# A change to a kernel

A Trainium2 kernel in Tile. Each change is traced through the code before it is run; then its result is given, and at the end why.

## The inputs

From the reference program:

~~~python
D_MODEL = 1024
BATCH = 1
SEQ = 1024
DEPTH = 2
N_MIXERS = 2
N_A_LAYERS = (DEPTH + 1) // 2
N_B_LAYERS = DEPTH // 2
DN_HEADS = 8
DN_HEAD_DIM = 128
DN_KEY = DN_HEADS * DN_HEAD_DIM
DN_VAL = DN_HEADS * DN_HEAD_DIM
DN_QKV = 2 * DN_KEY + DN_VAL
DN_IN = DN_QKV + DN_VAL + 2 * DN_HEADS
DN_CONV = 4
DN_CHUNK = 64
CF_CH = D_MODEL
CF_KERNEL = 31
FF_DIM = 4 * D_MODEL
ALPHA = (2.0 * DEPTH) ** 0.25
BETA_INIT = (8.0 * DEPTH) ** -0.25
N_MOD = 6
LN_EPS = 1e-5
RMS_EPS = 1e-6
L2_EPS = 1e-6
kernel_name = "hybrid_gdn_conformer_deepnorm_adaln"
_drawn_inputs = setup_inputs
def setup_inputs(seed: int = 0) -> dict:
    key = jax.random.key(seed)
    ks = jax.random.split(key, 24)
    nrm = jax.random.normal
    f32 = jnp.float32
    x = nrm(ks[0], (BATCH, SEQ, D_MODEL), f32)
    c = nrm(ks[1], (BATCH, D_MODEL), f32)
    ada_w = nrm(ks[2], (DEPTH, D_MODEL, N_MOD * D_MODEL), f32) * (0.1 * D_MODEL ** -0.5)
    ada_b = nrm(ks[3], (DEPTH, N_MOD * D_MODEL), f32) * 0.01
    ln_g = 1.0 + 0.01 * nrm(ks[4], (DEPTH, 2, D_MODEL), f32)
    ln_b = 0.01 * nrm(ks[5], (DEPTH, 2, D_MODEL), f32)
    dn_w_in = nrm(ks[6], (N_A_LAYERS, D_MODEL, DN_IN), f32) * D_MODEL ** -0.5
    dn_conv_w = nrm(ks[7], (N_A_LAYERS, DN_CONV, DN_QKV), f32) * DN_CONV ** -0.5
    dn_a_log = jnp.log(jax.random.uniform(ks[8], (N_A_LAYERS, DN_HEADS), f32, 1.0, 16.0))
    dt = jnp.exp(jax.random.uniform(ks[9], (N_A_LAYERS, DN_HEADS), f32, float(np.log(1e-3)), float(np.log(1e-1))))
    dn_dt_bias = dt + jnp.log(-jnp.expm1(-dt))
    dn_norm_w = 1.0 + 0.01 * nrm(ks[10], (N_A_LAYERS, DN_HEAD_DIM), f32)
    dn_w_out = nrm(ks[11], (N_A_LAYERS, DN_VAL, D_MODEL), f32) * (BETA_INIT * DN_VAL ** -0.5)
    cf_w_in = nrm(ks[12], (N_B_LAYERS, D_MODEL, 2 * CF_CH), f32) * D_MODEL ** -0.5
    cf_dw_w = nrm(ks[13], (N_B_LAYERS, CF_KERNEL, CF_CH), f32) * CF_KERNEL ** -0.5
    cf_dw_b = 0.01 * nrm(ks[14], (N_B_LAYERS, CF_CH), f32)
    cf_ln_g = 1.0 + 0.01 * nrm(ks[15], (N_B_LAYERS, CF_CH), f32)
    cf_ln_b = 0.01 * nrm(ks[16], (N_B_LAYERS, CF_CH), f32)
    cf_w_out = nrm(ks[17], (N_B_LAYERS, CF_CH, D_MODEL), f32) * (BETA_INIT * CF_CH ** -0.5)
    ff_w1 = nrm(ks[18], (DEPTH, D_MODEL, FF_DIM), f32) * D_MODEL ** -0.5
    ff_w2 = nrm(ks[19], (DEPTH, FF_DIM, D_MODEL), f32) * (BETA_INIT * FF_DIM ** -0.5)
    return {"x": x, "c": c, "ada_w": ada_w, "ada_b": ada_b, "ln_g": ln_g, "ln_b": ln_b,
            "dn_w_in": dn_w_in, "dn_conv_w": dn_conv_w, "dn_a_log": dn_a_log,
            "dn_dt_bias": dn_dt_bias, "dn_norm_w": dn_norm_w, "dn_w_out": dn_w_out,
            "cf_w_in": cf_w_in, "cf_dw_w": cf_dw_w, "cf_dw_b": cf_dw_b, "cf_ln_g": cf_ln_g,
            "cf_ln_b": cf_ln_b, "cf_w_out": cf_w_out, "ff_w1": ff_w1, "ff_w2": ff_w2}
def setup_inputs(seed=0):
    import zlib
    import numpy as np
    out = dict(_drawn_inputs(seed))
    spreads = {}
    factors = {'ada_b': 4.273,
     'ln_g': 2.77,
     'dn_norm_w': 36.327,
     'cf_dw_b': 8.0,
     'cf_ln_g': 64.0,
     'cf_ln_b': 64.0,
     'ln_b': 6.63}
    for name, (base, spread) in spreads.items():
        noise = np.random.default_rng([zlib.crc32(name.encode()), seed]).standard_normal(out[name].shape)
        drawn = base * np.exp(spread * noise) if base else spread * noise
        out[name] = __import__('jax').numpy.asarray(drawn.astype(out[name].dtype))
    for name, factor in factors.items():
        out[name] = (out[name] * factor).astype(out[name].dtype)
    return out
~~~

## The kernel

This version passes the check below. Parts that the changes do not touch are left out, as marked.

~~~python
from contextlib import ExitStack
import numpy as np
import concourse.bass as bass
import concourse.tile as tile
from concourse import mybir
from concourse._compat import with_exitstack
F32 = mybir.dt.float32
F32R = mybir.dt.float32r
AF = mybir.ActivationFunctionType
ALU = mybir.AluOpType
PSUM = bass.MemoryType.PSUM
DRAM = bass.MemoryType.DRAM
P = 128
D = 1024
S = 1024
KT = D // P
HALF = 512
NH = 8
NCH = S // P
NC2 = NCH // 2
CONV = 4
CFK = 31
FF = 4096
ALPHA = 4.0 ** 0.25
LN_EPS = 1e-5
RMS_EPS = 1e-6
L2_EPS = 1e-6
NB = 16
SKEW0 = 2
SKEW1 = 6
C_ADAB = 0
C_LNG = C_ADAB + 96
C_LNB = C_LNG + 32
C_CONV = C_LNB + 32
C_NORM = C_CONV + 96
C_DW = C_NORM + 1
C_DWB = C_DW + 8 * CFK
C_CG = C_DWB + 8
C_CB = C_CG + 8
NCOLS = C_CB + 8
K_ID = 0
K_TRI = 1
K_STR = 2
K_LOW = 3
NCONST = 4
CONSTW = NCONST * P + NB * NB + 8
_mark = lambda s: None
@with_exitstack
def tile_hybrid(ctx, tc, xT, c, adaT, cols, rows, gates, w_gate, w_first, w_dn, w_dno, w_cf, w_cfo,
                w_1, w_2, consts, out):
    nc = tc.nc
    ve, sc, te, gp = nc.vector, nc.scalar, nc.tensor, nc.gpsimd
    uid = [0]
    def nm(s):
        uid[0] += 1
        return f"{s}_{uid[0]}"
    class Bufs:
        def __init__(self, name, **tags):
            self.stack = ExitStack()
            self.pool, self.tags = self.stack.enter_context(tc.tile_pool(name=name, bufs=1)), tags
        def __call__(self, tag, n=HALF, dt=F32, p=P):
            return self.pool.tile([p, n] if isinstance(n, int) else [p] + n, dt, name=nm(tag), tag=tag,
                                  bufs=self.tags.get(tag, 1))
        def close(self):
            self.stack.close()
    cb = Bufs("const")
    hb = Bufs("act", tz=3, lo=20)
    wb = Bufs("weights", raw=3, whi=2, wlo=2)
    sm = Bufs("small", st=2, mv=2, rs=2, nb=2, ssn=2, nk=2, br2=6, eq=6, gl=6, ss=3, Rt=2, vt=2)
    dr = ctx.enter_context(tc.tile_pool(name="dr", bufs=1, space=DRAM))
    pstack = ExitStack()
    banks = {}
    def psum_phase(**tags):
        pstack.close()
        banks["pool"] = pstack.enter_context(tc.tile_pool(name=nm("psum"), bufs=1, space=PSUM))
# ... lines 76 to 82 stand in the diff
        return slice(hf * HALF, (hf + 1) * HALF)
    mod = [[cb(f"mod{l}_{j}", KT) for j in range(6)] for l in range(2)]
    condb = cb("condb", D)
    def raw_tile(ap):
        raw = wb("raw", 1024)
        nc.sync.dma_start(raw, ap)
        return raw
    def ada(l, j, k):
        raw = raw_tile(adaT[l, j * KT + k])
        ve.tensor_tensor_reduce(out=raw, in0=raw, in1=condb, op0=ALU.mult, op1=ALU.add,
                                scale=1.0, scalar=0.0, accum_out=mod[l][j][:, k:k + 1])
        a = C_ADAB + l * 48 + j * KT + k
        m = mod[l][j][:, k:k + 1]
        ve.scalar_tensor_tensor(m, m, 1.0 if j in (1, 2, 4, 5) else 0.0, col[:, a:a + 1], op0=ALU.add, op1=ALU.add)
    ada_left = [(l, j, k) for l, j in ((0, 2), (0, 3), (0, 4), (0, 5), (1, 0), (1, 1), (1, 2), (1, 3), (1, 4), (1, 5))
                for k in range(KT)]
    def ada_some(n):
        for _ in range(min(n, len(ada_left))):
            ada(*ada_left.pop(0))
    def load_w(ap):
        raw = raw_tile(ap)
        hi = wb("whi", 1024, F32R)
        sc.copy(hi, raw)
        lo = wb("wlo", 1024, F32R)
        ve.tensor_tensor(lo, raw, hi.bitcast(F32), op=ALU.subtract)
        return hi, lo
    def mm3(ps, w, off, acts, first=True, last=True):
        n = len(acts)
        for i, (ah, al) in enumerate(acts):
            s_ = slice(off + i * P, off + (i + 1) * P)
            te.matmul(ps, lhsT=w[0][:, s_], rhs=ah, start=(first and i == 0), stop=False)
            te.matmul(ps, lhsT=w[0][:, s_], rhs=al, start=False, stop=False)
            te.matmul(ps, lhsT=w[1][:, s_], rhs=ah, start=False, stop=(last and i == n - 1))
    H = [[None] * KT, [None] * KT]
    AX = [[None] * KT, [None] * KT]
    def ax_tile(k, hf):
        return hb(f"ax{k}_{hf}")
    def lo_of(lo, x32, hi):
        ve.tensor_tensor(lo, x32, hi.bitcast(F32), op=ALU.subtract)
    def put_h(k, hf, hi_op, x32):
        hi, lo = hb(f"hh{k}_{hf}", dt=F32R), hb("lo", dt=F32R)
        hi_op(hi)
        lo_of(lo, x32, hi)
        H[hf][k] = (hi, lo)
    def power(o, i, e):
# ... lines 128 to 133 stand in the diff
    col = cb("col", NCOLS)
    nc.sync.dma_start(col, cols)
    def h0(k, hf):
        t = hb("tz")
        nc.sync.dma_start(t, xT[k][:, half_of(hf)])
        s_, b_ = mod[0][1][:, k:k + 1], mod[0][0][:, k:k + 1]
# ... lines 140 to 146 stand in the diff
        h0(k, 0)
        w = load_w(w_first[k])
        for n, ps in enumerate(first):
            mm3(ps, w, n * P, [H[0][k]], k == 0, k == KT - 1)
    kcl = cb("kcl", CONSTW)
    nc.sync.dma_start(kcl, consts)
    kc = kcl[:, 0:NCONST * P].rearrange("p (n m) -> p n m", m=P)
    low16 = kc[:, K_LOW, :]
    eye = kcl[:, NCONST * P:NCONST * P + NB * NB]
    blk_mask = kcl[:, NCONST * P + NB * NB:]
    gate_c = cb("gate_c", [2, NH])
    nc.sync.dma_start(gate_c, gates.rearrange("(o a) h -> o a h", o=1).broadcast_to([P, 2, NH]))
    ident = kc[:, K_ID, :]
    ones = cb("ones", 1)
    gp.memset(ones, 1.0)
    expo = {}
    for e in (0.5, -0.5):
# ... lines 164 to 172 stand in the diff
    hist = dp("hist", [24, CONV - 1])
    gp.memset(hist, 0.0)
    states = [dp(f"S{h}", P) for h in range(NH)]
    beta, gam, negam, kdec, gdr = {}, {}, {}, {}, {}
    def v3(t):
        return t.rearrange("p (c m) -> p c m", m=P)
    def bc_col(t2d):
        return t2d.unsqueeze(2).broadcast_to(VC)
    def flat(t):
        return t.rearrange("p h c -> p (h c)")
    def token_gates(hf):
        if hf == 0:
            ps = first[0]
        else:
            gw = load_w(w_gate)
            ps = bank("pd")
# ... lines 189 to 194 stand in the diff
        gv = gps[:, 0:64].rearrange("p (c t h) -> p t h c", t=2, h=NH)
        def tile_(name):
            return dp(f"{name}{hf}", [NH, NC2])
# ... lines 198 to 217 stand in the diff
        te.matmul(ps[:, n:2 * n], lhsT=kc[:, K_STR, :], rhs=flat(gcol), start=True, stop=True)
        gm, ng, kd = [tile_(x) for x in ("gam", "negam", "kdec")]
        ve.tensor_copy(flat(gm), ps[:, 0:n])
# ... lines 221 to 226 stand in the diff
        ve.tensor_copy(grow, ps[0:n, 0:P])
# ... lines 228 to 241 stand in the diff
        if hf == 0:
            gp.tensor_copy(hist[:, nt, :], pre[:, HALF:])
        a = db(tag)
        b_ = C_CONV + nt * CONV
        sc.activation(a, ps, AF.Copy, scale=col[:, b_ + 3:b_ + 4])
        for j in range(3):
# ... lines 248 to 267 stand in the diff
        br2 = sm("br2", NC2)
        ve.reciprocal(br2, ssn[:, 0, :])
# ... lines 270 to 285 stand in the diff
            te.matmul(g[:, blk(j)], lhsT=k[:, blk(j)], rhs=k[:, blk(j)], start=True, stop=True)
# ... lines 287 to 311 stand in the diff
            t = T[:, 0:i + 1, i + 1:]
# ... lines 313 to 353 stand in the diff
                              start=True, stop=True)
# ... lines 355 to 363 stand in the diff
            ch = hf * NC2 + j
            cs = blk(j)
            if ch == 0:
                Rt = vn[:, cs]
            else:
                pp = bank("ps")
# ... lines 370 to 430 stand in the diff
    lb = Bufs("ln", tl=2)
    def ln_stats(r, tt):
        st = sm("st", [2, 6])
        pss = []
        for g in range(2):
            ps = bank("pp")
            for j in range(4):
                te.transpose(ps[:, blk(j)], r[g * 4 + j][:, blk(tt)], ident)
            ve.bn_stats(st[:, g, :], ps)
            pss.append(ps)
        mv = sm("mv", 2)
        ve.bn_aggr(mv, st)
        rs = sm("rs", 1)
        gp.tensor_scalar(rs, mv[:, 1:2], LN_EPS, None, op0=ALU.add)
        power(rs, rs, -0.5)
        nb = sm("nb", 1)
        ve.scalar_tensor_tensor(nb, mv[:, 0:1], -1.0, rs, op0=ALU.mult, op1=ALU.mult)
        return mv, rs, nb, pss
    def ln_tok(r, tt):
        _, rs, nb, pss = ln_stats(r, tt)
        xn = [hb("lo"), hb("lo")]
        for g in range(2):
            sc.activation(xn[g], pss[g], AF.Identity, bias=nb, scale=rs)
        return xn
    def ln_back(r, evac):
        xs = [ln_tok(r, tt) for tt in range(4)]
        for k in range(KT):
            ps = bank("ps")
            for tt in range(4):
                te.transpose(ps[:, blk(tt)], xs[tt][k // 4][:, blk(k % 4)], ident)
            evac(k, ps)
    def mod_cols(l, which):
        a = (l * 2 + which) * KT
        g, b = col[:, C_LNG + a:C_LNG + a + KT], col[:, C_LNB + a:C_LNB + a + KT]
        shift, scale = (mod[l][3], mod[l][4]) if which == 0 else (mod[l + 1][0], mod[l + 1][1])
        o = cb(f"lnc{l}_{which}", [4, KT])
        ve.tensor_mul(o[:, 0], g, scale)
        ve.tensor_mul(o[:, 1], b, scale)
        ve.tensor_add(o[:, 1], o[:, 1], shift)
        ve.tensor_scalar(o[:, 2], g, ALPHA, None, op0=ALU.mult)
        ve.tensor_scalar(o[:, 3], b, ALPHA, None, op0=ALU.mult)
        return o
    def ln_mod(hf, o):
        r = list(AX[hf])
        def evac(k, ps):
            sg, sb, ag, ab = [o[:, i, k:k + 1] for i in range(4)]
            h32 = lb("tl")
            ve.tensor_scalar(h32, ps, sg, sb, op0=ALU.mult, op1=ALU.add)
            put_h(k, hf, lambda hi: sc.activation(hi, ps, AF.Identity, bias=sb, scale=sg), h32)
# ... lines 480 to 492 stand in the diff
        for f in range(4):
            w = load_w(w_1[l, ci * 4 + f])
            ada_some(per)
            for hf in halves:
                ps = bank("pd")
                mm3(ps, w, 0, H[hf])
                r = hb("tz")
                sc.activation(r, ps, AF.Relu)
                s_ = mb("ts")
                hi, lo = mb("xh", dt=F32R), mb("xl", dt=F32R)
                sc.activation(hi, r, AF.Square)
                if len(halves) == 1:
                    sc.activation(s_, r, AF.Square)
                else:
                    ve.scalar_tensor_tensor(s_, ps, 0.0, r, op0=ALU.max, op1=ALU.mult)
                lo_of(lo, s_, hi)
                hid[hf].append((hi, lo))
        return hid
    def mlp_down(l, ci, hid, per=0):
        _mark(f'm{l}_dn{tuple(hid)}')
        for dp_ in range(KT // 2):
            w = load_w(w_2[l, ci, dp_])
            if dp_ % 2:
                ada_some(per)
            for j in range(2):
                for hf in hid:
                    ps = bank("pd")
                    mm3(ps, w, j * 512, hid[hf])
                    resid(ps, dp_ * 2 + j, hf, mod[l][5])
# ... lines 522 to 538 stand in the diff
    for ci in range(1, SKEW0):
        mlp(mb, 0, ci, 0, 1, per=2)
    mb.close()
    mb = Bufs("cf", xh=4, xl=4, ts=2, cv=10, u=5)
    CV = [[None] * KT, [None] * KT]
    chist = cb("chist", [KT, CFK - 1])
    gp.memset(chist, 0.0)
    def cf_in(hf, ct):
        _mark(f'cfin{hf}')
        wv, wg = load_w(w_cf[ct]), load_w(w_cf[KT + ct])
        pv, pg = bank("pd"), bank("pd")
        mm3(pv, wv, 0, H[hf])
        mm3(pg, wg, 0, H[hf])
        sg = hb("tz")
        sc.activation(sg, pg, AF.Sigmoid)
        u = mb("u", HALF + CFK - 1)
        gp.tensor_copy(u[:, 0:CFK - 1], chist[:, ct, :])
        ve.tensor_tensor(u[:, CFK - 1:], pv, sg, op=ALU.mult)
        if hf == 0:
            gp.tensor_copy(chist[:, ct, :], u[:, HALF:])
        _mark(f'conv{hf}')
        at = tc.cur_priority
        tc.cur_priority = at + 4000
        cv = mb("cv")
        b_ = C_DW + ct * CFK
        sc.activation(cv, u[:, CFK - 1:], AF.Identity, bias=col[:, C_DWB + ct:C_DWB + ct + 1],
                      scale=col[:, b_ + CFK - 1:b_ + CFK])
        for j in range(CFK - 1):
            ve.scalar_tensor_tensor(cv, u[:, j:j + HALF], col[:, b_ + j:b_ + j + 1], cv, op0=ALU.mult, op1=ALU.add)
        tc.cur_priority = at
        CV[hf][ct] = cv
    def ln_silu(hf):
        _mark(f'lncf{hf}')
        def evac(k, ps):
            s_ = lb("tl")
            sc.activation(s_, ps, AF.Silu, bias=col[:, C_CB + k:C_CB + k + 1], scale=col[:, C_CG + k:C_CG + k + 1])
            put_h(k, hf, lambda hi: sc.copy(hi, s_), s_)
        ln_back(CV[hf], evac)
    def cf_out(hf):
        _mark(f'cfo{hf}')
        out_proj(w_cfo, mod[1][2], hf)
        _mark(f'ln10_{hf}')
        ln_mod(hf, o10)
    def ln01(hf):
        _mark(f'ln01_{hf}')
        ln_mod(hf, o01)
    def pieces(l, ci, hf):
        h_ = {}
        def up():
            h_.update(mlp_up(mb, l, ci, (hf,)))
        return [up, lambda: mlp_down(l, ci, h_)]
    for ci in range(SKEW0, 8):
        mlp(mb, 0, ci, 0, per=1)
    ada_some(100)
    o01, o10 = mod_cols(0, 1), mod_cols(1, 0)
    ln01(0)
    fill = [p_ for ci in range(SKEW0, 8) for p_ in pieces(0, ci, 1)]
    for p_ in fill[:2]:
        p_()
    fill = fill[2:]
    cf_in(0, 0)
    for ct in range(1, KT):
        cf_in(0, ct)
        fill.pop(0)()
    while len(fill) > 2:
        fill.pop(0)()
    ln_silu(0)
    for p_ in fill:
        p_()
    ln01(1)
    cf_out(0)
    fill = [p_ for ci in range(SKEW1) for p_ in pieces(1, ci, 0)]
    for ct in range(4):
        cf_in(1, ct)
    for ct in range(4, KT):
        fill.pop(0)()
        cf_in(1, ct)
    while len(fill) > 3:
        fill.pop(0)()
    ln_silu(1)
    fill.pop(0)()
    cf_out(1)
    fill.pop(0)()
    fill.pop(0)()
# ... lines 623 to 625 left out
    mb = Bufs("mlp1", xh=8, xl=8, ts=2)
# ... lines 627 to 630 left out
    for i in range(2):
        for g in range(2):
            nc.sync.dma_start(rw[i][g], rows[i:i + 1, half_of(g)].broadcast_to([P, HALF]))
    def ln_last(hf, tt):
        _mark(f'fin{hf}')
        mv, rs, nb, pss = ln_stats(AX[hf], tt)
        t0 = (hf * 4 + tt) * P
        xn = [hb("lo"), hb("lo")]
        ve.scalar_tensor_tensor(xn[0], pss[0], mv[:, 0:1], rw[0][0], op0=ALU.subtract, op1=ALU.mult)
        sc.activation(xn[1], pss[1], AF.Identity, bias=nb, scale=rs)
        ve.scalar_tensor_tensor(xn[0], xn[0], rs, rw[1][0], op0=ALU.mult, op1=ALU.add)
        gp.tensor_tensor(xn[1], xn[1], rw[0][1], op=ALU.mult)
        gp.tensor_tensor(xn[1], xn[1], rw[1][1], op=ALU.add)
        for g in range(2):
            nc.sync.dma_start(out[t0:t0 + P, half_of(g)], xn[g])
# ... lines 646 to 648 left out
    for q in range(2):
        qs = slice(q * 256, (q + 1) * 256)
        _mark('m1_last')
        for dp_ in range(KT // 2):
            w = load_w(w_2[1, 7, dp_])
            for j in range(2):
                ps = bank("pd")
                k = dp_ * 2 + j
                mm3(ps[:, 0:256], w, j * 512, [(a[:, qs], b[:, qs]) for a, b in hid[1]])
                ve.scalar_tensor_tensor(AX[1][k][:, qs], ps[:, 0:256], mod[1][5][:, k:k + 1], AX[1][k][:, qs],
                                        op0=ALU.mult, op1=ALU.add)
# ... lines 660 to 664 left out
    for b in (sm, wb, hb, cb):
# ... lines 666 to 669 left out
def _cols(v):
    return v.reshape(-1, P).T
def _consts():
    i = np.arange(P)
    r, c_ = i[:, None], i[None, :]
    m = [r == c_, r <= c_, r > c_, ((r // NB) % 2 == 1) & (c_ // NB == r // NB - 1),
         np.broadcast_to(np.eye(NB).reshape(1, -1), (P, NB * NB)), r // NB == np.arange(8)[None, :]]
    return np.concatenate([a.astype(np.float32) for a in m], axis=1)
def layout(x, c, ada_w, ada_b, ln_g, ln_b, dn_w_in, dn_conv_w, dn_a_log, dn_dt_bias,
           dn_norm_w, dn_w_out, cf_w_in, cf_dw_w, cf_dw_b, cf_ln_g, cf_ln_b, cf_w_out, ff_w1, ff_w2):
    cols = np.concatenate([
# ... lines 681 to 683 left out
        cf_dw_w[0].reshape(CFK, KT, P).transpose(2, 1, 0).reshape(P, KT * CFK),
# ... lines 685 to 687 left out
    return {
        "xT": x[0].T.reshape(KT, P, S),
# ... lines 690 to 693 left out
        "gates": np.stack([dn_a_log[0], dn_dt_bias[0]]),
        "w_gate": _wtiles(wg)[0],
        "w_first": np.concatenate([wg] + [dn_w_in[0][:, n * P:(n + 1) * P] for n in (8, 0, 16, 9, 1, 17, 10)],
                                  axis=1).reshape(KT, P, 1024),
        "w_dn": _wtiles(dn_w_in[0][:, :4096]),
        "w_dno": _wtiles(dn_w_out[0]),
# ... lines 700 to 705 left out
def kernel(**inputs):
# ... lines 707 to 711 left out
    for name, a in layout(**{k: np.asarray(v) for k, v in inputs.items()}).items():
        a = np.ascontiguousarray(a)
        arrays[f"in_{name}_dram"] = a
        args.append(nc.dram_tensor(f"in_{name}_dram", a.shape, mybir.dt.from_np(a.dtype), kind="ExternalInput").ap())
    args.append(nc.dram_tensor("out_0_dram", (S, D), F32, kind="ExternalOutput").ap())
# ... lines 717 to 720 left out
~~~

## The check

Each version is built for the chip and then run in the instruction-level simulator with its race detector on. The run must end, and the outputs must be finite and agree with the reference within bounds. A version can fail by a data race, a semaphore race, a deadlock, NaN or inf, wrong values, a read of memory that it has not written, or a refusal by the build. The simulator fills memory that was never written with NaN and refuses most reads of bytes that still belong to an earlier tile. Tile gives a tile its slot at its first write; tiles of one tag take their slots in the order in which the code first writes them, while other ready work may be reordered; a deadlock over slots is found when the kernel is built.

## Change 1, to the kernel above

~~~diff
--- before.py
+++ after.py
@@ -76,7 +76,7 @@
         banks.update(tags)
     def bank(tag):
         return banks["pool"].tile([P, HALF], F32, name=nm(tag), tag=tag, bufs=banks[tag])
-    psum_phase(pd=2, pp=2, pi0=1, pi1=1, ps=2)
+    psum_phase(pd=2, pp=2, pi=2, ps=2)
     def blk(j):
         return slice(j * P, (j + 1) * P)
     def half_of(hf):
@@ -128,6 +128,26 @@
         gp.tensor_tensor(o, i, expo[e][:, 0:i.shape[1]], op=ALU.pow)
     def resid(ps, k, hf, g):
         ve.scalar_tensor_tensor(AX[hf][k], ps, g[:, k:k + 1], AX[hf][k], op0=ALU.mult, op1=ALU.add)
+    def x_again(k, hf):
+        AX[hf][k] = ax_tile(k, hf)
+        nc.sync.dma_start(AX[hf][k], xT[k][:, half_of(hf)])
+        gp.tensor_scalar(AX[hf][k], AX[hf][k], ALPHA, None, op0=ALU.mult)
+    def out_tile(w_dram, g, k, hf, per=0):
+        w = load_w(w_dram[k])
+        ada_some(per)
+        ps = bank("pd")
+        for j in range(KT):
+            mm3(ps, w, j * P, [H[hf][j]], j == 0, j == KT - 1)
+            if j < KT - 1:
+                yield
+        resid(ps, k, hf, g)
+        yield
+    def run(g):
+        for _ in g:
+            pass
+    def out_proj(w_dram, g, hf, per=0):
+        for k in range(KT):
+            run(out_tile(w_dram, g, k, hf, per))
     _mark('ada0')
     nc.sync.dma_start(condb, c.broadcast_to([P, D]))
     sc.activation(condb, condb, AF.Silu)
@@ -140,7 +160,7 @@
         x32 = hb("tz")
         sc.activation(x32, t, AF.Identity, bias=b_, scale=s_)
         put_h(k, hf, lambda hi: sc.activation(hi, t, AF.Identity, bias=b_, scale=s_), x32)
-    first = [bank(t) for t in ("pd", "pd", "pp", "pp", "pi0", "pi1", "ps")]
+    first = [bank(t) for t in ("pd", "pd", "pp", "pp", "pi", "pi", "ps")]
     for k in range(KT):
         ada(0, 0, k)
         ada(0, 1, k)
@@ -164,9 +184,11 @@
         expo[e] = cb(nm("expo"), NC2)
         gp.memset(expo[e], e)
     dp = Bufs("dnp")
-    db = Bufs("dn", pre=2, k=4, q=4, v=2, NT=2, VT=2, W=2, A=2, X=2, T=1, Xc=2)
+    db = Bufs("dn", pre=2, k=4, q=4, v=2, NT=2, A=2, Xc=2, o=2, gb=2)
     VC = [P, NC2, P]
     GS = [P, NH, NC2]
+    future = dp("future", P)
+    ve.tensor_scalar(future, kc[:, K_TRI, :], -1.0, 1.0e30, op0=ALU.add, op1=ALU.mult)
     nea = dp("nea", NH)
     sc.activation(nea, gate_c[:, 0, :], AF.Exp)
     ve.tensor_scalar(nea, nea, -1.0, None, op0=ALU.mult)
@@ -189,6 +211,8 @@
             mm3(ps, gw, 0, H[hf])
         gt = hb("tz")
         sc.copy(gt[0:16, :], ps[0:16, :])
+        if hf:
+            yield
         gps = bank("pp")
         for j in range(NC2):
             te.transpose(gps[:, j * 16:(j + 1) * 16], gt[0:16, blk(j)], ident[0:16, 0:16])
@@ -198,20 +222,21 @@
         b_, gx, gy, gz, gq, gcol = [tile_(n) for n in ("beta", "gx", "gy", "gz", "gq", "gcol")]
         sc.activation(b_, gv[:, 0], AF.Sigmoid)
         ve.tensor_tensor(gx, gv[:, 1], gate_c[:, 1, :].unsqueeze(2).broadcast_to(GS), op=ALU.add)
-        ve.tensor_scalar(gy, gx, -1.0, None, op0=ALU.mult)
-        ve.tensor_tensor(gy, gx, gy, op=ALU.min)
-        sc.activation(gy, gy, AF.Exp)
-        ve.tensor_scalar(gz, gy, 2.0, None, op0=ALU.add)
+        sc.activation(gy, gx, AF.Abs)
+        sc.activation(gy, gy, AF.Exp, scale=-1.0)
+        gp.tensor_scalar(gz, gy, 2.0, None, op0=ALU.add)
         ve.reciprocal(gz, gz)
-        ve.tensor_mul(gy, gy, gz)
-        ve.tensor_mul(gz, gy, gy)
-        ve.tensor_scalar(gq, gz, 2.0 / 19.0, 2.0 / 17.0, op0=ALU.mult, op1=ALU.add)
+        gp.tensor_mul(gy, gy, gz)
+        gp.tensor_mul(gz, gy, gy)
+        gp.tensor_scalar(gq, gz, 2.0 / 19.0, 2.0 / 17.0, op0=ALU.mult, op1=ALU.add)
         for t_ in range(15, 0, -2):
-            ve.tensor_mul(gq, gq, gz)
-            ve.tensor_scalar(gq, gq, 2.0 / t_, None, op0=ALU.add)
-        ve.tensor_mul(gq, gq, gy)
-        ve.scalar_tensor_tensor(gq, gx, 0.0, gq, op0=ALU.max, op1=ALU.add)
-        ve.tensor_tensor(gcol, gq, nea.unsqueeze(2).broadcast_to(GS), op=ALU.mult)
+            gp.tensor_mul(gq, gq, gz)
+            gp.tensor_scalar(gq, gq, 2.0 / t_, None, op0=ALU.add)
+        gp.tensor_mul(gq, gq, gy)
+        gp.tensor_scalar(gx, gx, 0.0, None, op0=ALU.max)
+        gp.tensor_add(gq, gq, gx)
+        gp.tensor_tensor(gcol, gq, nea.unsqueeze(2).broadcast_to(GS), op=ALU.mult)
+        yield
         n = NH * NC2
         ps = bank("pp")
         te.matmul(ps[:, 0:n], lhsT=kc[:, K_TRI, :], rhs=flat(gcol), start=True, stop=True)
@@ -221,6 +246,7 @@
         sc.activation(flat(kd), ps[:, n:2 * n], AF.Exp)
         sc.activation(ng, gm, AF.Exp)
         ve.tensor_scalar(ng, ng, -1.0, None, op0=ALU.mult)
+        yield
         ps = bank("pp")
         te.transpose(ps[0:n, 0:P], flat(gm), ident)
         grow = dp("grow", P, p=n)
@@ -228,14 +254,18 @@
         d = dr.tile([NH, HALF], F32, name=nm("gdr"))
         nc.sync.dma_start(d.rearrange("h (c p) -> (h c) p", p=P), grow)
         beta[hf], gam[hf], negam[hf], kdec[hf], gdr[hf] = b_, gm, ng, kd, d
-    def conv_tile(nt, hf, tag):
+        yield
+    def proj_tile(nt, hf, tag, out):
         i = 1 + 3 * (nt % 8) + (1, 0, 2)[nt // 8]
         if hf == 0 and i < len(first):
             ps = first[i]
         else:
             w = load_w(w_dn[nt])
             ps = bank("pd")
-            mm3(ps, w, 0, H[hf])
+            for j in range(KT):
+                mm3(ps, w, j * P, [H[hf][j]], j == 0, j == KT - 1)
+                if j < KT - 1:
+                    yield
         pre = db("pre", HALF + CONV - 1)
         gp.tensor_copy(pre[:, 0:CONV - 1], hist[:, nt, :])
         sc.copy(pre[:, CONV - 1:], ps)
@@ -248,20 +278,50 @@
             ve.scalar_tensor_tensor(a, pre[:, j:j + HALF], col[:, b_ + j:b_ + j + 1], a,
                                     op0=ALU.mult, op1=ALU.add)
         sc.activation(a, a, AF.Silu)
-        return a
-    def head_prep(h, hf, k, q, v):
-        kd = hb(f"ax{6 + h % 2}_{1 - hf}")
+        out[tag] = a
+        yield
+    def z_tile(h, hf):
+        w = load_w(w_dn[24 + h])
+        ada_some(1)
+        ps = bank("pd")
+        for j in range(KT):
+            mm3(ps, w, j * P, [H[hf][j]], j == 0, j == KT - 1)
+            if j < KT - 1:
+                yield
+        AX[hf][h] = ax_tile(h, hf)
+        sc.activation(AX[hf][h], ps, AF.Silu)
+        yield
+    def temp(kind, u):
+        i = {"V": u % 2, "kd": 2 + u % 3, "E": 5 + u % 3}[kind]
+        return hb(f"ax{i}_{1 if u < 10 else 0}")
+    def head_gb(u, d):
+        hf, h = divmod(u, NH)
+        d["gb"] = db("gb")
+        nc.sync.dma_start(d["gb"], gdr[hf][h:h + 1, :].broadcast_to([P, HALF]))
+    def head_prep(u, d):
+        hf, h = divmod(u, NH)
+        k, q, v, gb = d["k"], d["q"], d["v"], d["gb"]
+        E = temp("E", u)
+        for j in range(NC2):
+            ve.scalar_tensor_tensor(E[:, blk(j)], gb[:, blk(j)], gam[hf][:, h, j:j + 1], future,
+                                    op0=ALU.subtract, op1=ALU.min)
+        sc.activation(E, E, AF.Exp)
+        sc.activation(gb, gb, AF.Exp)
+        gl = sm("gl", NC2)
+        gp.tensor_copy(gl, v3(gb)[:, :, P - 1])
+        kd = temp("kd", u)
         ssn = sm("ssn", [2, NC2])
-        sq = db("sq")
         for i, t in enumerate((k, q)):
             ps = bank("pp")
             for j in range(NC2):
                 te.transpose(ps[:, blk(j)], t[:, blk(j)], ident)
-            for j in range(NC2):
-                sc.activation(sq[:, blk(j)], ps[:, blk(j)], AF.Square, accum_out=ssn[:, i, j:j + 1])
             if i == 0:
                 for j in range(NC2):
                     sc.activation(kd[:, blk(j)], ps[:, blk(j)], AF.Copy, scale=kdec[hf][:, h, j:j + 1])
+            for j in range(NC2):
+                sc.activation(ps[:, blk(j)], ps[:, blk(j)], AF.Square, accum_out=ssn[:, i, j:j + 1])
+            if i == 0:
+                yield
         gp.tensor_scalar(flat(ssn), flat(ssn), L2_EPS, None, op0=ALU.add)
         nk = sm("nk", NC2)
         power(nk, ssn[:, 0, :], 0.5)
@@ -270,16 +330,7 @@
         ve.tensor_mul(br2, br2, beta[hf][:, h, :])
         eq = sm("eq", NC2)
         ve.tensor_scalar(eq, ssn[:, 1, :], RMS_EPS * P, None, op0=ALU.mult)
-        gb = db("gb")
-        nc.sync.dma_start(gb, gdr[hf][h:h + 1, :].broadcast_to([P, HALF]))
-        E = hb(f"ax{h % 3}_{1 - hf}")
-        ve.tensor_tensor(v3(E), v3(gb), bc_col(gam[hf][:, h, :]), op=ALU.subtract)
-        gp.affine_select(v3(E), v3(E), pattern=[[0, NC2], [1, P]], compare_op=ALU.is_ge, fill=-1.0e30,
-                         base=0, channel_multiplier=-1)
-        sc.activation(E, E, AF.Exp)
-        sc.activation(gb, gb, AF.Exp)
-        gl = sm("gl", NC2)
-        gp.tensor_copy(gl, v3(gb)[:, :, P - 1])
+        yield
         NT = db("NT")
         g = bank("pp")
         for j in range(NC2):
@@ -287,25 +338,31 @@
         for j in range(NC2):
             ve.scalar_tensor_tensor(NT[:, blk(j)], g[:, blk(j)], br2[:, j:j + 1], E[:, blk(j)],
                                     op0=ALU.mult, op1=ALU.mult)
+        d["NT"] = NT
+        head_diag(u, d)
+        yield
+        vn = hb("lo")
+        ps = bank("pp")
+        for j in range(NC2):
+            te.transpose(ps[:, blk(j)], v[:, blk(j)], ident)
+        ve.tensor_tensor(v3(vn), v3(ps), bc_col(nk), op=ALU.mult)
+        yield
         g = bank("pp")
         for j in range(NC2):
             te.matmul(g[:, blk(j)], lhsT=k[:, blk(j)], rhs=q[:, blk(j)], start=True, stop=True)
         ve.tensor_tensor(E, g, E, op=ALU.mult)
         ve.tensor_tensor(q, q, gb, op=ALU.mult)
-        vn = hb("lo")
-        ps = bank("pp")
-        for j in range(NC2):
-            te.transpose(ps[:, blk(j)], v[:, blk(j)], ident)
-        ve.tensor_tensor(v3(vn), v3(ps), bc_col(nk), op=ALU.mult)
-        return br2, eq, gl, E, kd, vn, NT
-    def head_inv(h, hf, NT):
-        pi = f"pi{h % 2}"
+        d.update(br2=br2, eq=eq, gl=gl, E=E, kd=kd, vn=vn)
+        yield
+    def head_diag(u, d):
         d_in = dr.tile([P, HALF], F32, name=nm("d_in"), tag="d_in", bufs=2)
-        nc.sync.dma_start(d_in, NT)
-        A, X, T = db("A", [NB, NB], p=32), db("X", [NB, NB], p=32), db("T", [NB, NB], p=32)
+        nc.sync.dma_start(d_in, d["NT"])
+        d["A"] = db("A", [NB, NB], p=32)
         for ch in range(NC2):
             diag = bass.AP(d_in.tensor, d_in.offset + ch * P, [[NB * HALF + NB, 8], [HALF, NB], [1, NB]])
-            nc.sync.dma_start(A[ch * 8:(ch + 1) * 8], diag)
+            nc.sync.dma_start(d["A"][ch * 8:(ch + 1) * 8], diag)
+    def head_sub(u, d):
+        A, X, T = d["A"], db("X", [NB, NB], p=32), db("T", [NB, NB], p=32)
         gp.tensor_copy(X, eye[0:32].rearrange("p (a b) -> p a b", a=NB))
         for i in range(NB - 1):
             sh = [32, i + 1, NB - 1 - i]
@@ -313,41 +370,54 @@
             ve.tensor_tensor(t, X[:, 0:i + 1, i:i + 1].broadcast_to(sh), A[:, i:i + 1, i + 1:].broadcast_to(sh),
                              op=ALU.mult)
             ve.tensor_tensor(X[:, 0:i + 1, i + 1:], X[:, 0:i + 1, i + 1:], t, op=ALU.subtract)
+            if i % 3 == 2 and i < NB - 2:
+                yield
         d_out = dr.tile([32, NB * NB], F32, name=nm("d_out"), tag="d_out", bufs=2)
         nc.sync.dma_start(d_out, X.rearrange("p a b -> p (a b)"))
         Xc = db("Xc", [NC2, NB])
         nc.sync.dma_start(Xc, bass.AP(d_out.tensor, d_out.offset, [[NB, P], [8 * NB * NB, NC2], [1, NB]]))
-        V, VT, W = hb(f"ax{3 + h % 3}_{1 - hf}"), db("VT"), db("W")
+        d["Xc"] = Xc
+        yield
+    def head_inv(u, d):
+        NT = d["NT"]
+        V, VT, W = temp("V", u), db("VT"), db("W")
+        d["V"] = V
         sh = [P, NC2, 8, NB]
-        ve.tensor_tensor(V.rearrange("p (c j b) -> p c j b", c=NC2, j=8), Xc.unsqueeze(2).broadcast_to(sh),
+        ve.tensor_tensor(V.rearrange("p (c j b) -> p c j b", c=NC2, j=8), d["Xc"].unsqueeze(2).broadcast_to(sh),
                          blk_mask.unsqueeze(1).unsqueeze(3).broadcast_to(sh), op=ALU.mult)
         def transposed(n):
-            ps = bank(pi)
+            ps = bank("pi")
             for j in range(NC2):
                 te.transpose(ps[0:n, j * n:(j + 1) * n], V[0:n, j * P:j * P + n], ident[0:n, 0:n])
             sc.copy(VT[0:n].rearrange("p (c m) -> p c m", c=NC2)[:, :, 0:n],
                     ps[0:n, 0:NC2 * n].rearrange("p (c m) -> p c m", c=NC2))
         def at(t, j, r, c, n):
             return t[r:r + n, j * P + c:j * P + c + n]
+        yield
         transposed(P)
-        ps = bank(pi)
+        yield
+        ps = bank("pi")
         for j in range(NC2):
             te.matmul(ps[:, blk(j)], lhsT=NT[:, blk(j)], rhs=VT[:, blk(j)], start=True, stop=True)
         ve.tensor_tensor(v3(W), v3(ps), low16.unsqueeze(1).broadcast_to(VC), op=ALU.mult)
-        ps = bank(pi)
+        yield
+        ps = bank("pi")
         for j in range(NC2):
             te.matmul(ps[:, blk(j)], lhsT=W[:, blk(j)], rhs=V[:, blk(j)], start=True, stop=True)
         ve.tensor_tensor(V, V, ps, op=ALU.subtract)
+        yield
         for b_, n in ((32, P), (64, 64)):
             transposed(n)
-            w = bank(pi)
+            yield
+            w = bank("pi")
             for j in range(NC2):
                 for r in range(0, P, 2 * b_):
                     te.matmul(at(w, j, r + b_, r, b_), lhsT=at(NT, j, r, r + b_, b_), rhs=at(VT, j, r, r, b_),
                               start=True, stop=True)
             for r in range(0, P, 2 * b_):
                 sc.copy(v3(W)[r + b_:r + 2 * b_, :, r:r + b_], v3(w)[r + b_:r + 2 * b_, :, r:r + b_])
-            x = bank(pi)
+            yield
+            x = bank("pi")
             for j in range(NC2):
                 for r in range(0, P, 2 * b_):
                     te.matmul(at(x, j, r, r + b_, b_), lhsT=at(W, j, r + b_, r, b_), rhs=at(V, j, r + b_, r + b_, b_),
@@ -355,9 +425,11 @@
             for r in range(0, P, 2 * b_):
                 sc.activation(v3(V)[r:r + b_, :, r + b_:r + 2 * b_], v3(x)[r:r + b_, :, r + b_:r + 2 * b_], AF.Copy,
                               scale=-1.0)
-        return V
-    def head_scan(h, hf, k, q, V, br2, eq, gl, E, kd, vn):
-        o_tok = db("o")
+            yield
+    def head_scan(u, d):
+        hf, h = divmod(u, NH)
+        k, q, V, E, kd, vn = [d[n] for n in ("k", "q", "V", "E", "kd", "vn")]
+        d["o"] = o_tok = db("o")
         ss = sm("ss", NC2)
         St = states[h]
         for j in range(NC2):
@@ -370,61 +442,132 @@
                 te.matmul(pp[:, 0:P], lhsT=k[:, cs], rhs=St, start=True, stop=True)
                 Rt = sm("Rt", P)
                 ve.scalar_tensor_tensor(Rt, pp[:, 0:P], negam[hf][:, h, j:j + 1], vn[:, cs], op0=ALU.mult, op1=ALU.add)
+            yield
             pu = bank("ps")
             te.matmul(pu[:, 0:P], lhsT=V[:, cs], rhs=Rt, start=True, stop=True)
             vt = sm("vt", P)
-            ve.tensor_scalar(vt, pu[:, 0:P], br2[:, j:j + 1], None, op0=ALU.mult)
+            ve.tensor_scalar(vt, pu[:, 0:P], d["br2"][:, j:j + 1], None, op0=ALU.mult)
+            yield
             po = bank("ps")
+            if ch < NCH - 1:
+                pS = bank("ps")
+                te.matmul(pS[:, 0:P], lhsT=kd[:, cs], rhs=vt, start=True, stop=True)
             if ch:
                 te.matmul(po[:, 0:P], lhsT=q[:, cs], rhs=St, start=True, stop=False)
             te.matmul(po[:, 0:P], lhsT=E[:, cs], rhs=vt, start=(ch == 0), stop=True)
             if ch < NCH - 1:
-                pS = bank("ps")
-                te.matmul(pS[:, 0:P], lhsT=kd[:, cs], rhs=vt, start=True, stop=True)
                 if ch == 0:
                     ve.tensor_copy(St, pS[:, 0:P])
                 else:
-                    ve.scalar_tensor_tensor(St, St, gl[:, j:j + 1], pS[:, 0:P], op0=ALU.mult, op1=ALU.add)
+                    ve.scalar_tensor_tensor(St, St, d["gl"][:, j:j + 1], pS[:, 0:P], op0=ALU.mult, op1=ALU.add)
             sc.copy(o_tok[:, cs], po[:, 0:P])
             sc.activation(po[:, 0:P], po[:, 0:P], AF.Square, accum_out=ss[:, j:j + 1])
-        ve.scalar_tensor_tensor(ss, ss, 1.0 / P, eq, op0=ALU.mult, op1=ALU.add)
-        power(ss, ss, -0.5)
-        ve.tensor_tensor(v3(o_tok), v3(o_tok), bc_col(ss), op=ALU.mult)
+            if j == NC2 - 1:
+                ve.scalar_tensor_tensor(ss, ss, 1.0 / P, d["eq"], op0=ALU.mult, op1=ALU.add)
+                power(ss, ss, -0.5)
+                ve.tensor_tensor(v3(o_tok), v3(o_tok), bc_col(ss), op=ALU.mult)
+            yield
+    def head_out(u, d):
+        hf, h = divmod(u, NH)
         ps = bank("ps")
         for j in range(NC2):
-            te.transpose(ps[:, blk(j)], o_tok[:, blk(j)], ident)
-        AX[hf][h] = ax_tile(h, hf)
-        sc.copy(AX[hf][h], ps)
-    def head(h, hf):
-        _mark(f'proj{hf}{h}')
-        k, q, v = conv_tile(8 + h, hf, "k"), conv_tile(h, hf, "q"), conv_tile(16 + h, hf, "v")
-        _mark(f'prep{hf}{h}')
-        br2, eq, gl, E, kd, vn, NT = head_prep(h, hf, k, q, v)
-        _mark(f'inv{hf}{h}')
-        V = head_inv(h, hf, NT)
-        _mark(f'scan{hf}{h}')
-        head_scan(h, hf, k, q, V, br2, eq, gl, E, kd, vn)
-    def out_gate(hf):
-        for h in range(NH):
-            w = load_w(w_dn[24 + h])
-            ada_some(1)
-            ps = bank("pd")
-            mm3(ps, w, 0, H[hf])
-            z = hb("tz")
-            sc.activation(z, ps, AF.Silu)
-            ve.scalar_tensor_tensor(AX[hf][h], z, col[:, C_NORM:C_NORM + 1], AX[hf][h], op0=ALU.mult, op1=ALU.mult)
-        for h in range(NH):
-            put_h(h, hf, lambda hi: sc.copy(hi, AX[hf][h]), AX[hf][h])
-    for hf in range(2):
-        _mark(f'gates{hf}')
-        token_gates(hf)
-        for h in range(NH):
-            head(h, hf)
-            if hf == 0:
-                _mark('h0B')
-                h0(h, 1)
-        _mark(f'z{hf}')
-        out_gate(hf)
+            te.transpose(ps[:, blk(j)], d["o"][:, blk(j)], ident)
+        ve.scalar_tensor_tensor(AX[hf][h], ps, col[:, C_NORM:C_NORM + 1], AX[hf][h], op0=ALU.mult, op1=ALU.mult)
+        yield
+    def slot(dense, *streams):
+        at = []
+        n = sum(c_ for _, c_, _ in dense)
+        i = 0
+        for lab, c_, g in dense:
+            for _ in range(c_):
+                at.append(((i + 0.5) / n, 1, len(at), lab, g))
+                i += 1
+        for lab, c_, a, b, g in streams:
+            for j in range(c_):
+                at.append((a + (b - a) * (j + 0.5) / c_, 0, len(at), lab, g))
+        for _, _, _, lab, g in sorted(at, key=lambda e: e[:3]):
+            _mark(lab)
+            next(g, None)
+    heads = [{} for _ in range(2 * NH)]
+    def tile_of(u, tag):
+        hf, h = divmod(u, NH)
+        return (f"proj{hf}{h}", KT, proj_tile({"q": 0, "k": 8, "v": 16}[tag] + h, hf, tag, heads[u]))
+    def gate_of(i):
+        hf, h = divmod(i, NH)
+        return (f"z{hf}", KT, z_tile(h, hf))
+    order = [(u, t_) for u in range(2 * NH) for t_ in "kqv"]
+    order[6:12] = [(2, "k"), (2, "q"), (3, "k"), (3, "q"), (2, "v"), (3, "v")]
+    done = 7
+    with tc.manual_schedule(engines={mybir.EngineType.PE}):
+        gates = token_gates(0)
+        next(gates)
+        for u, t_ in order[:done]:
+            _mark(f"proj0{u}")
+            run(tile_of(u, t_)[2])
+        plan = {0: (3, 0), 1: (1, 2), 2: (1, 2), 3: (0, 3), 4: (3, 1)}
+        plan.update({t_: (3, 0) for t_ in range(5, 12)})
+        plan.update({t_: (3, 1) for t_ in range(12, 16)})
+        plan.update({16: (0, 2), 17: (0, 2), 18: (0, 0)})
+        dno0 = {17: (3,), 18: (6, 0, 4)}
+        zs = 0
+        for t_ in range(19):
+            np_, nz = plan[t_]
+            for k in dno0.get(t_, ()):
+                x_again(k, 0)
+            dense = [gate_of(zs + i) for i in range(nz)] + [tile_of(*o_) for o_ in order[done:done + np_]]
+            dense += [("dno0", KT, out_tile(w_dno, mod[0][2], k, 0, 1)) for k in dno0.get(t_, ())]
+            done, zs = done + np_, zs + nz
+            st = []
+            if t_ == 0:
+                st.append(("gates0", 2, 0.9, 1.0, gates))
+            if t_ == 8:
+                st.append(("gates1", 3, 0.0, 1.5, gates))
+            u = t_ - 4
+            if 0 <= u:
+                st.append((f"scan{u // 8}{u % 8}", 1, 0.6, 0.7, head_out(u, heads[u])))
+            u = t_ - 3
+            if 0 <= u < 16:
+                st.append((f"scan{u // 8}{u % 8}", 12, 0.0, 1.0, head_scan(u, heads[u])))
+            u = t_ - 2
+            if 0 <= u < 16:
+                st.append((f"inv{u // 8}{u % 8}", 10, 0.0, 1.0, head_inv(u, heads[u])))
+            u = t_ - 1
+            if 0 <= u < 16:
+                st.append((f"prep{u // 8}{u % 8}", 5, 0.0, 0.4, head_prep(u, heads[u])))
+                st.append((f"inv{u // 8}{u % 8}", 5, 0.4, 0.9, head_sub(u, heads[u])))
+            _mark('h0B')
+            for k in {1: [0], 2: [1], 3: [2, 3], 4: [4], 5: [5], 6: [6], 7: [7]}.get(t_, []):
+                h0(k, 1)
+            slot(dense, *st)
+            if t_ == 7:
+                gates = token_gates(1)
+                _mark("gates1")
+                next(gates)
+            if t_ < 16:
+                head_gb(t_, heads[t_])
+            if t_ in (8, 9, 10):
+                for k in (range(5), (5,), (6,))[t_ - 8]:
+                    _mark('og')
+                    put_h(k, 0, lambda hi: sc.copy(hi, AX[0][k]), AX[0][k])
+            if t_ == 11:
+                _mark('og')
+                put_h(7, 0, lambda hi: sc.copy(hi, AX[0][7]), AX[0][7])
+            if t_ >= 17:
+                for k in (range(5), (5,))[t_ - 17]:
+                    _mark('og')
+                    put_h(k, 1, lambda hi: sc.copy(hi, AX[1][k]), AX[1][k])
+        for k in (7, 1, 2, 5):
+            x_again(k, 0)
+        _mark('dno0')
+        run(out_tile(w_dno, mod[0][2], 7, 0, 1))
+        _mark('scan17')
+        run(head_out(15, heads[15]))
+        _mark('og')
+        for k in (6, 7):
+            put_h(k, 1, lambda hi: sc.copy(hi, AX[1][k]), AX[1][k])
+        _mark('dno0')
+        for k in (1, 2, 5):
+            run(out_tile(w_dno, mod[0][2], k, 0, 1))
     db.close()
     dp.close()
     psum_phase(pd=4, pp=2, ps=2)
@@ -480,13 +623,6 @@
             AX[hf][k] = ax_tile(k, hf)
             sc.activation(AX[hf][k], ps, AF.Identity, bias=ab, scale=ag)
         ln_back(r, evac)
-    def out_proj(w_dram, g, hf, per=0):
-        for k in range(KT):
-            w = load_w(w_dram[k])
-            ada_some(per)
-            ps = bank("pd")
-            mm3(ps, w, 0, H[hf])
-            resid(ps, k, hf, g)
     def mlp_up(mb, l, ci, halves, per=0):
         _mark(f'm{l}_up{halves}')
         hid = {hf: [] for hf in halves}
@@ -522,17 +658,15 @@
     def mlp(mb, l, ci, *halves, per=0):
         mlp_down(l, ci, mlp_up(mb, l, ci, halves, per), per)
     _mark('dno0')
-    for hf in range(2):
-        for k in range(KT):
-            AX[hf][k] = ax_tile(k, hf)
-            nc.sync.dma_start(AX[hf][k], xT[k][:, half_of(hf)])
-            gp.tensor_scalar(AX[hf][k], AX[hf][k], ALPHA, None, op0=ALU.mult)
-        _mark(f'dno{hf}')
-        out_proj(w_dno, mod[0][2], hf, 1)
-        if hf == 0:
-            o00 = mod_cols(0, 0)
-        _mark(f'ln00_{hf}')
-        ln_mod(hf, o00)
+    o00 = mod_cols(0, 0)
+    for k in range(KT):
+        x_again(k, 1)
+    _mark('ln00_0')
+    ln_mod(0, o00)
+    _mark('dno1')
+    out_proj(w_dno, mod[0][2], 1, 1)
+    _mark('ln00_1')
+    ln_mod(1, o00)
     mb = Bufs("mlp0", xh=8, xl=8, ts=2)
     mlp(mb, 0, 0, 0, per=1)
     mlp(mb, 0, 0, 1, per=1)
~~~

### Trace

1. The hunks, in order.
- PSUM tags `pi0`, `pi1` become `pi=2`; the total is 2+2+2+2 = 8 banks.
- New helpers `x_again`, `out_tile` (generator, bank `pd`), `run`, `out_proj`.
- `first` takes `pi` twice.
- `db` drops bufs for `VT`, `W`, `X`, `T` (now 1 each), gains `o=2, gb=2`; new `future` [P,P].
- `token_gates` yields; the softplus arithmetic moves to GpSimd, with `Abs` on ScalarE.
- `conv_tile` becomes `proj_tile`; new `z_tile`, `temp` (tags `ax{i}_{0|1}`), `head_gb`; the mask of `E` becomes a `min` with `future`; `Square` runs in place on PSUM.
- `head_inv` splits into `head_diag`, `head_sub`, `head_inv`.
- `head_scan` issues `pS` before `po`; `head_out` folds in the gate.
- A 19-slot schedule under `tc.manual_schedule` for PE.
- The old `out_proj` moves; the tail keeps half 1 only.

2. Does the mask keep its meaning? The old fill kept column c >= partition p. `K_TRI` is `r <= c_`, so `future` = (tri - 1)*1e30 is 0 for p <= c and -1e30 otherwise. `min(gb - gam, future)` gives -1e30 below the diagonal, where a positive difference used to be replaced, and above it clamps at 0 a difference of a falling cumulative sum. `Exp` then gives the same matrix. The softplus is exp(-|gx|), the series, then max(gx,0) + gq, as before. All GpSimd operands are SBUF tiles on the same partitions.

3. Are generators driven to their ends? `proj_tile`, `z_tile`, `out_tile`: 7+1 = 8 = KT. `head_prep`: 5 yields, 5 calls. `head_sub`: i = 2, 5, 8, 11 (14 fails `i < 14`), plus one = 5. `head_inv`: 4 + 2*3 = 10. `head_scan`: 3*4 = 12. Gates 0: 3 yields, one `next` plus 2. Gates 1: 4 yields, one plus 3 at positions 0.25, 0.75, 1.25, so before `head_gb(8)`. Every count matches.

4. Are projections ready for `head_prep(u)` at slot u+1? `done` runs 7, 10 (slot 0), 11, 12, 12, 15 (slot 4), then +3 to 48 at slot 15. Prep 2 at slot 3 needs (2,v) = order[10], done in slot 1; prep 3 needs order[11], slot 2; prep u >= 4 needs 3u+3, reached at slot u. The prologue order[:7] gives i = 1..6 from `first`, and (2,k) has i = 7, so it loads. Half 1 projections start at slot 8; `h0(7, 1)` is at slot 7.

5. Gate tiles. `zs` reaches 2, 4, 7, 8 over slots 1 to 4, then 9..12 over slots 12 to 15, 14, 16. `head_out(u)` at slot u+4 needs z(u): z8 is the first dense item of slot 12 (position below 0.25) and `head_out(8)` sits at 0.65. All z of half 0 precede `put_h(k, 0)` at slot 8, and the last half 0 projection is slot 7. z15 is in slot 17, and `put_h(k, 1)` follows `slot(...)`. `put_h(0..4, 0)` after slot 8 follows `head_out(4)`; `put_h(0..4,1)` after 17 follows `head_out(13)`; k = 6, 7 follow `head_out(15)`. No early read here.

6. Can the one-slot `ax` tags deadlock? V(u) lives slots u+2..u+3 on tag u%2; V(u+2) comes at u+4. kd and E live u+1..u+3; the same tag returns at u+4. For u < 10 the suffix is 1: V8 (`ax0_1`) ends slot 11, z8 writes at 12; V9 (`ax1_1`) ends 12, z9 at 13; kd8 (`ax4_1`) ends 11, kd9 (`ax2_1`) ends 12, z10 at 14. For u >= 10: kd10 `ax3_0` and E10 `ax6_0` at slot 11, freed after slots 8 and 10; E11 `ax7_0` at 12, freed after 11; V10 `ax0_0` at 12. `x_again(3,0)` at 17 follows kd13 (ends 16); at 18, `ax6_0` (E13), `ax0_0` (V14, ends 17), `ax4_0` (kd14, ends 17) are free; E15 is `ax5_0`, V15 `ax1_0`, kd15 `ax2_0`, reloaded only after slot 18. All eight k are covered once.

7. The `k` and `q` tags, 4 slots. k(u) is freed by the scan at u+3. k3 is written in slot 0 as the fourth; k4 in slot 4 after scan 0; k(u) at slot u needs scan(u-4) at u-1. `v=2`: v2 (slot 1, late) needs prep 0 (0 to 0.4 of slot 1); v3 likewise in slot 2. `NT`, `A`, `Xc`, `o`, `gb` with 2 slots live at most two slots each.

8. The `lo` tag, 20 slots. Before slot 8: 8 for H[0], 8 for H[1], and `vn` of up to three heads: 19. After slot 8, `put_h(0..4, 0)` adds five while old H[0] los were released by the last slot 7 matmuls. Steady state stays 8 + 8 + 3. After slot 17 new H[1] replaces old, whose readers ended with z15. In the tail, `ln_mod(0)` takes 8 `xn` while gated H[1] holds 8 and H[0] gated is released: 16. Then `evac` adds one lo per k; `xs[tt][0]` frees after k = 3, so the peak is 16 + 4 = 20. At k = 4..7: 8 + 4 + 8 = 20. It fits with no spare; the transposes for k = 3 precede the fifth allocation.

9. PSUM tags under a fixed PE order. `po` and `pS` take both `ps` slots within one step; `pS` is written first, `po` second, and both are read within that step. `head_out` allocates between steps with nothing held by a later instruction. `gps` (`pp`) needs first[2] (q0), read in the prologue; `gps` is read before the yield. But `gates = token_gates(0); next(gates)` traces `bank("pp")` transposes before the prologue: first[2] is freed by `sc.copy(pre...)` and the `activation(a, ps, Copy)` on ScalarE. The gate `Sigmoid` on `gv` is traced earlier on ScalarE, yet only PE order is fixed, so the ready copies run first. Whether the builder treats other engines so inside the manual region is not printed; the passing code had the same allocation order with `gps` before `conv_tile`, and what closes it is that those copies need no later PE work. PE next waits on `pd` for (2,k), freed by first[0], read at once.

10. `pd`: dense items are sequential, so one tile accumulates over 8 steps while the previous is evacuated. `start` is set only at j = 0, and each live tile owns its bank, so interleaved groups cannot clear its bits; the Trainium skill, PSUM — Partial Sum Buffer, states the clearing covers only the bank of the output. In `head_prep` the `kd` copy precedes the in-place fp32 `Square`, a legal 4-byte write. In `head_scan` `po` reads `St` before the traced update.

11. `mod` columns. `ada_some(1)` in z0..z7 supplies mod[0][2]; z8..z15 give (0,3); the eight `out_tile` calls give (0,4), complete before `mod_cols(0, 0)`. SBUF: `db` loses `sq`, one `VT`, one `W`, one `X` and gains one `o`, one `gb`, plus 512 B of `future`: no growth.

12. No fault is certain. The riskiest places are the `lo` tag at exactly 20 in `ln_mod(0, o00)`, closed by the release of `xs[tt][0]` after k = 3, and a slot deadlock under the fixed PE order, closed by the tag tables of steps 6 and 7. The forecast is a pass, with deadlock next.

Verdict before the run: it passes the check (chance of passing: 66 in 100).

### Result

The version passed the check.

## Why change 1 passed

A near version read memory that it had not written, or went out of bounds:

~~~text
RuntimeError: Attempt to read data for sbuf tensor mod0_5_7_77 (id: 11) accessed memory that's uninitialized
~~~

From that version to this one:

~~~diff
--- before.py
+++ after.py
@@ -665,5 +665,5 @@
     ln_mod(0, o00)
     _mark('dno1')
-    out_proj(w_dno, mod[0][2], 1)
+    out_proj(w_dno, mod[0][2], 1, 1)
     _mark('ln00_1')
     ln_mod(1, o00)
~~~

The tightest place is the supply of the `mod` columns. The rule comes from the code: `ada_some(n)` writes one column per entry of `ada_left`, in the order (0,2), (0,3), (0,4), (0,5), and each write must be traced before the column's first read.

The 16 `z_tile` calls give (0,2) and (0,3). The eight half 0 `out_tile(w_dno, mod[0][2], k, 0, 1)` calls give (0,4). `out_proj(w_dno, mod[0][2], 1, 1)` passes `per=1` and gives all eight columns of (0,5) before `mlp(mb, 0, 0, 0, per=1)`.

The near version passed only `hf=1`, so `per` stayed 0. Then `mlp_up` wrote columns 0 to 3, and `mlp_down` wrote column 4 at `dp_` = 1. `resid(ps, dp_ * 2 + j, hf, mod[l][5])` at `dp_` = 2, `j` = 1 asks for column 5, which is written only at `dp_` = 3. The message names `mod0_5_7_77`, the tile `mod[0][5]`; it names no column or reader, so column 5 in `resid` is the likely first read. The 7 matches the `nm` counter, not a column.

The original loop also called `out_proj(w_dno, mod[0][2], hf, 1)`. The pass is a simulator result; the chip is not run.

The trace in hindsight. Steps 3 to 7 (yield counts, tag lifetimes) carried the forecast, and their numbers recount correctly. Step 11 counted `ada_some` only through (0,4) and never reached `mod[0][5]`, where the near version broke; step 12 ranked other risks first.

Step 8 is false in "the peak is 16 + 4 = 20" and "no spare": the lo of `evac(3)` is written after the k = 3 transposes, the last readers of `xs[tt][0]`, so the peak is 16 + 3 = 19, and 8 + 4 + 7 = 19 before k = 7.

Step 9 rested on a guess about `tc.manual_schedule`. The result settles that doubt and the slot deadlock for this build.

To carry over. When a change moves or re-signs calls that drain a deferred work list such as `ada_some(per)`, count the entries popped up to the first read of every tile on the list, including readers in unchanged code after the diff, and check that no positional argument falls back to its default.
